# A change to a kernel

A Trainium2 kernel in raw Bass. Each change is traced through the code before it is run; then its result is given, and at the end why.

## The inputs

From the reference program:

~~~python
D_MODEL = 1024
BATCH = 1
SEQ = 512
DEPTH = 2
GRID_W = 64
CTX_LEN = 256
CONV_W = 1024
CONV_K = 3
N_HEADS = 8
N_KV_HEADS = 2
HEAD_DIM = 128
GROUP = N_HEADS // N_KV_HEADS
Q_BLOCK = 128
ROPE_THETA = 10000.0
ROPE_AXIS_DIM = HEAD_DIM // 2
ROPE_PAIRS = ROPE_AXIS_DIM // 2
ATTN_SCALE = HEAD_DIM ** -0.5
GLA_HEADS = 4
GLA_DK = D_MODEL // 2
GLA_DV = D_MODEL
GLA_DKH = GLA_DK // GLA_HEADS
GLA_DVH = GLA_DV // GLA_HEADS
GLA_RANK = 16
GLA_TAU = 16.0
GLA_CHUNK = 64
N_BRANCH = 3
EPS = 1e-6
IN_SPLITS = (CONV_W, CONV_W, CONV_W, CONV_W,
             N_HEADS * HEAD_DIM, N_KV_HEADS * HEAD_DIM, N_KV_HEADS * HEAD_DIM,
             N_HEADS * HEAD_DIM,
             GLA_DK, GLA_DK, GLA_DV, GLA_RANK, GLA_RANK, GLA_DV,
             N_BRANCH * D_MODEL)
IN_WIDTH = sum(IN_SPLITS)
DEPTH_2 = 1
HEAD_DIM_2 = 64
A_HEADS = 4
A_VDIM = 2 * HEAD_DIM_2
B_HEADS = 8
B_KV_HEADS = 2
B_WINDOW = 128
C_HEADS = 8
C_KV_HEADS = 2
CMP_BLOCK = 32
CMP_STRIDE = 16
CMP_HIDDEN = 256
def setup_inputs(seed=0):
    out = dict(first_inputs(seed))
    for name, value in second_inputs(seed + 1).items():
        if name != "x":
            out[name + "_2"] = value
    return out
def setup_inputs(seed=0):
    import zlib
    import numpy as np
    out = dict(_drawn_inputs(seed))
    spreads = {}
    factors = {'g_post': 3.087,
     'q_norm_g': 8.0,
     'k_norm_g': 8.0,
     'b_decay_fwd': 8.0,
     'b_decay_bwd': 8.0,
     'gla_norm_g': 7.551,
     'b_gate': 8.0,
     'sinks_2': 50.693,
     'qk_gain_2': 3.066,
     'diff_subln_2': 4.12}
    for name, (base, spread) in spreads.items():
        noise = np.random.default_rng([zlib.crc32(name.encode()), seed]).standard_normal(out[name].shape)
        drawn = base * np.exp(spread * noise) if base else spread * noise
        out[name] = __import__('jax').numpy.asarray(drawn.astype(out[name].dtype))
    for name, factor in factors.items():
        out[name] = (out[name] * factor).astype(out[name].dtype)
    return out
~~~

## The kernel

This version passes the check below. Parts that the changes do not touch are left out, as marked.

~~~python
from contextlib import ExitStack, contextmanager
import numpy as np
import concourse.bass as bass
from concourse import mybir
F32 = mybir.dt.float32
F32R = mybir.dt.float32r
ACT = mybir.ActivationFunctionType
ALU = mybir.AluOpType
AX = mybir.AxisListType
ds = bass.ds
P = 128
D = 1024
KT = D // P
LAT, CTX = 512, 256
ALL = LAT + CTX
LT, CT = LAT // P, CTX // P
# ... lines 17 to 36 left out
AQ, AK, AV = 0, 512, 1024
# ... lines 38 to 44 left out
NB2 = 31
BUCKETS = 32
TOE = LAT + P - 1
FF = 4096
R_BADA, R_GPRE, R_GPOST, R_CONV, R_GLAG, R_BG, R_QG, R_KG, R_C = 0, 24, 32, 40, 64, 66, 90, 91, 92
# ... lines 50 to 55 left out
def phases_to(name):
    return PHASES.index(name) + 1
S_GAIN, S_SUB, S_MIX, S_MLP = 0, 8, 9, 17
S_ROWS = 25
RING = 4
# ... lines 61 to 93 left out
    return np.concatenate([np.asarray(v, np.float32) for v in c.values()], axis=1)
# ... lines 95 to 102 left out
def constants2():
    dist = LAT - 1 - np.arange(TOE)
    n = np.maximum(dist, 0)
    nf = np.maximum(n, 1).astype(np.float32)
    large = 16 + (np.log(nf / np.float32(16)) / np.float32(np.log(128 / 16)) * 16).astype(np.int32)
    bucket = np.where(n < 16, n, np.minimum(large, BUCKETS - 1))
    out = np.zeros((P, 2 * (TOE + 1) + 2 * LT * 32), np.float32)
    for w, ok in enumerate((dist >= 0, (dist >= 0) & (dist < 128))):
# ... lines 111 to 117 stand in the diff
    m[:, 1, :, :NB2] = np.where(keep, 0, NEG)
    return out
class Steps:
    def __init__(self, eng, sem):
        self.eng, self.sem, self.base, self.k = eng, sem, 0, 0
    def __call__(self, ins):
        ins.then_inc(self.sem, 1)
        self.k += 1
    def settle(self):
        self.eng.wait_ge(self.sem, self.base + self.k)
    @contextmanager
    def loop(self, i, n, per):
        start = self.base + self.k
        self.base, self.k = start + i * per, 0
        yield
        assert self.k == per, (self.k, per)
        self.base, self.k = start + n * per, 0
class Turns:
    def __init__(self, size):
        self.size, self.k, self.add = size, 0, 0
# ... lines 138 to 141 left out
    def number(self):
        return self.k + self.add * self.size
    def next(self):
        self.k += 1
# ... lines 146 to 148 left out
    def loop(self, i, n, per):
        assert per % self.size == 0, per
        start = self.k
        self.add = i * (per // self.size)
        yield
        assert self.k == start + per, (self.k - start, per)
        self.k, self.add = start + n * per, 0
N_INPUTS = 3 + 10 * DEPTH + 5
def two_blocks(nc, a, out, stop=None):
    ctx = ExitStack()
    with ctx:
        def sb(name, shape):
            return ctx.enter_context(nc.sbuf_tensor(name, shape, F32))
        def sem(name):
            return ctx.enter_context(nc.semaphore(name))
# ... lines 164 to 172 left out
        def as_part(x):
            at = x.offset
# ... lines 175 to 190 left out
        stage, zz = sb("stage", [P, ALL]), sb("zz", [P, 2, ALL])
# ... lines 192 to 215 left out
        ident, ones, blk, anti, rot = (const(n) for n in ("ident", "ones", "blk", "anti", "rot"))
# ... lines 217 to 277 left out
        cmask = con2[:, 2 * (TOE + 1):].rearrange("p (k t c) -> p k t c", k=2, t=LT)
        vA = take_con(LT, 512)
        vB, vS, vW = (take_con(LT, P) for _ in range(3))
        y2 = take(12, LAT, at=0)
        acc2 = acc
        kB, kS, kW = take(LAT, at=base), take(LAT), take(LAT)
        gates = take(LT, 24)
        kc = take(64)
        vc = take(2, 64)
        lam, sinkb = small[:, 50:54], small[:, 54:62]
        stat2 = small[:, 64:96].rearrange("p (a b) -> p a b", a=4)
        n2sq, n2ln, n2rs, n2raw = take(LAT), take(LAT), take(LAT), take(LAT)
        assert used[0] >= base + 4 * ALL
        base2 = used[0]
# ... lines 292 to 297 left out
        w1v = take(16, 256, at=base2)
        tk = take(2, LAT, at=4096)
        posrow = take(2, P)
        pos = take(2, 16)
        tpos = take(2, 2 * NB2, 16)
# ... lines 303 to 315 stand in the diff
        h3 = take(KT, LAT)
        ob = take(LT, D, at=0)
        def parts(hi, lo):
            return as_part(hi), as_part(lo)
        roundA = rounded.rearrange("p (f n) -> p f n", f=KT)
        round2 = rounded.rearrange("p (f n) -> p f n", f=12)
        hP = parts(xT[:], hT[:])
# ... lines 323 to 329 left out
        def bank(b, n=512):
            return ps[:, b * 512:b * 512 + n]
# ... lines 332 to 336 left out
        w_used = sem("w_used")
        w_rounded, w_split = sem("w_rounded"), sem("w_split")
# ... lines 339 to 343 left out
        phase, inputs_in, out_done = sem("phase"), sem("inputs_in"), sem("out_done")
# ... lines 345 to 361 left out
        zf_tanh, zz_done = sem("zf_tanh"), sem("zz_done")
        gin_landed, acc_made = [sem(f"gin_landed{s}") for s in range(4)], sem("acc_made")
        relb_ready = sem("relb_ready")
        in2, tab2_turned, rows_done, rows_kept = sem("in2"), sem("tab2_turned"), sem("rows_done"), sem("rows_kept")
# ... lines 366 to 390 stand in the diff
            if isinstance(j, int):
# ... lines 392 to 398 stand in the diff
            return [(0, LAT)] + ([(LAT, ALL)] if n == ALL else [])
        def gla_units(l):
            fwd = [4, 5, 0, 1, 2, 3]
            bwd = [5, 4, 3, 2, 1, 0]
# ... lines 403 to 419 left out
        GLA_FILL = [[6, 6, 6, 6], [7, 6, 6, 5]]
        GLA_PLACES = [[12, 12, 12, 12], [13, 12, 12, 12]]
        def gla_fillers(l, i):
            gates = [(2, f) for f in range(KT)] + [(0, f) for f in range(KT)]
            first = sum(GLA_FILL[l][:i]) - 2 * i
            mine = gates[first:first + GLA_FILL[l][i] - 2]
            return [(None, 2 * i), (None, 2 * i + 1)] + mine
        def fill_edges(l, i):
            steps, places = KT * GLA_FILL[l][i], GLA_PLACES[l][i]
# ... lines 429 to 442 left out
        def _(sp):
            tiles = Turns(RING)
            def load(src, kt=KT, m=P):
                if not (isinstance(tiles.number(), int) and tiles.number() < RING):
                    sp.wait_ge(w_used, tiles.number() + 1 - RING)
                v = src.rearrange("(k p) m -> p k m", p=P)
                s = tiles.slot()
                for h in (64, 0):
                    sp.dma_start(ring[h:h + 64, s, 0:kt, 0:m], v[h:h + 64]).then_inc(w_landed[s], 16)
                tiles.next()
            def rows(dst, r, src, c0=0):
# ... lines 454 to 572 left out
            sp.dma_start(sinkb, a["sinks_2"].to_broadcast([P, 8])).then_inc(in2, 16)
            keep_x(LAT, KT)
            for c in (AV + 2 * P, AV + 3 * P, BV, CKV + 3 * P, BK, CKV + 2 * P, CKV + 4 * P, CKV + 5 * P):
                load(w[:, c:c + P])
            load(w[:, CG:CG + 24], m=24)
            def load_halves(c, i):
                sp.wait_ge(w_used, tiles.number() + 1 - RING)
# ... lines 580 to 599 stand in the diff
                    for s in range(2):
                        load(w[:, ds(i * 256 + MG2 + b * D + s * P, P)])
                        src = wbr[:, ds(i * 256 + s * P, P)]
                        if b == 0:
                            load(src, 4)
                        else:
                            sp.wait_ge(w_used, tiles.number() + 1 - RING)
# ... lines 607 to 627 left out
        def _(pool):
            tiles, splits = Turns(RING), Turns(RING)
            v = nc.gpsimd
            def split(kt=KT, m=P):
                s, h = tiles.slot(), splits.slot()
                pool.wait_ge(w_landed[s], tiles.earlier() * 32 + 32)
                pool.wait_ge(w_used, tiles.number() + 1 - RING)
                raw = ring[:, s, 0:kt, 0:m]
                hi = rounded_tile(h)[:, 0:kt, 0:m]
                v.tensor_tensor(hi, raw, ones[:, 0:m].unsqueeze(1).to_broadcast([P, kt, m]), ALU.mult).then_inc(w_rounded, 1)
                pool.wait_ge(w_rounded, splits.number() + 1)
                v.tensor_tensor(ringR[:, s, 0:kt, 0:m], raw, hi.bitcast(F32), ALU.subtract).then_inc(w_split, 1)
# ... lines 640 to 670 left out
        def _(pe):
            tiles, uses, splits = Turns(RING), Turns(2), Turns(RING)
# ... lines 673 to 679 left out
            def all_read():
                for s in range(2):
                    pe.wait_ge(pair_free[s], uses.uses_of(s))
# ... lines 683 to 686 left out
            def this_tile():
                return rounded_tile(splits.slot()), ringR[:, tiles.slot()]
# ... lines 689 to 693 left out
            def product_of_parts(o, w, x, first, last):
                mm(o, w[0], x[0], first, False)
                mm(o, w[0], x[1], False, False)
                return mm(o, w[1], x[0], False, last)
# ... lines 698 to 845 left out
                    def turn(t, free):
                        pe.wait_ge(prob_done, u0 + t + 1)
                        pe.wait_ge(*free)
                        for s in range(NT if t < LT else CT):
                            x = nc.tensor.transpose(bank(4, 1024)[:, s * P:(s + 1) * P],
                                                    prob[:, t % 2, s * P:(s + 1) * P], ident)
                        x.then_inc(turned, 1)
# ... lines 853 to 1016 left out
            def block_norm_mm(c, m, n=LAT):
                pe.wait_ge(sq2_ready, c + 1)
                pe.wait_ge(rs2_ready, c)
                mm(bank(3, n), m, n2sq[:, 0:n], True, True).then_inc(ms2_done, 1)
# ... lines 1021 to 1041 left out
            for kv in range(2):
                nc.tensor.transpose(bank(6 + kv, 16), posrow[0:16, kv], ident[0:16, 0:16]).then_inc(tab2_turned, 1)
# ... lines 1044 to 1062 left out
            pe.wait_ge(hid_ready, 4)
            for g in range(2):
                for k in range(2):
                    o = k * 62 + g * NB2
                    last = mm(bank(2)[0:NB2, g * 64:(g + 1) * 64], hid[:, 1, o:o + NB2], w2v[:, k], k == 0, k == 1)
# ... lines 1068 to 1148 stand in the diff
            for b in range(3):
                with pe.Fori(0, KT // 2) as i, tiles.loop(i, KT // 2, 4), uses.loop(i, KT // 2, 4), splits.loop(i, KT // 2, 4):
                    for s in range(2):
                        turned_tile(hP, LAT)
                        pe.wait_ge(part_lo, parts_made[0])
# ... lines 1154 to 1162 left out
            with pe.Fori(0, 4) as i, tiles.loop(i, 4, 8), uses.loop(i, 4, 2):
                for _ in range(2):
                    pe.wait_ge(pair_free[uses.slot()], uses.earlier())
                    for f in range(4):
# ... lines 1167 to 1170 left out
                        last.then_inc(w_used, 1)
# ... lines 1172 to 1184 left out
        def _(act):
# ... lines 1186 to 1188 left out
            def do(o, i, f, **kw):
                return nc.scalar.activation(o, i, f, **kw)
            def phase_end(name):
                act.drain().then_inc(phase, 1)
                ends[0] += 3
                act.wait_ge(phase, ends[0])
                return name == stop
            def product():
                act.wait_ge(w_used, tiles.number() + 1)
                return uses.slot()
            def release(ins):
                ins.then_inc(pair_free[uses.slot()], 1)
                skip()
            def skip(n=1):
                for _ in range(n):
                    tiles.next()
                    uses.next()
# ... lines 1206 to 1208 left out
            def inverse_root(dst, lnbuf, src, count, sem_read=None):
                ins = do(lnbuf, src, ACT.Ln, scale=1.0 / count, bias=eps)
                if sem_read is None:
                    own(ins)
                    own.settle()
                else:
                    ins.then_inc(sem_read[0], 1)
                    act.wait_ge(*sem_read)
                return do(dst, lnbuf, ACT.Exp, scale=-0.5)
# ... lines 1218 to 1316 left out
                    def exp(t):
                        w = ALL if t < LT else CTX
                        act.wait_ge(max_done, u0 + t + 1)
                        do(bank(6, w), bank(6, w), ACT.Exp, scale=HD ** -0.5, bias=stat[:, t % 2, 1:2],
                           accum_out=stat[:, t % 2, 2:3]).then_inc(exp_done, 1)
# ... lines 1322 to 1463 left out
            def square2(c, src, n=LAT):
                act.wait_ge(ms2_done, c)
                do(n2sq[:, 0:n], src, ACT.Square).then_inc(sq2_ready, 1)
            def root2(c, count, n=LAT):
                act.wait_ge(ms2_done, c + 1)
                act.wait_ge(n2_ready, c)
                inverse_root(n2rs[:, 0:n], n2ln[:, 0:n], bank(3, n), count).then_inc(rs2_ready, 1)
# ... lines 1471 to 1473 left out
            def keep(c, src):
                act.wait_ge(n2_ready, c)
                return do(n2raw, src, ACT.Copy)
            def normed2(c):
                p = product()
                square2(c, bank(2 * p))
                release(keep(c, bank(2 * p)))
                root2(c, 64)
# ... lines 1482 to 1503 left out
            for kv in range(2):
                act.wait_ge(hid_done, kv + 1)
                do(hx[:, 2 * kv, 0:124], bank(6 - 2 * kv, 124), ACT.Copy).then_inc(hx_ready, 1)
                act.wait_ge(gelu_arg, kv + 1)
                do(hx[:, 2 * kv + 1, 0:124], hx[:, 2 * kv + 1, 0:124], ACT.Tanh, scale=GELU).then_inc(gelu_tanh, 1)
            act.wait_ge(hid_done, 3)
            square2(3, bank(0, 2 * NB2), 2 * NB2)
            root2(3, 64, 2 * NB2)
            act.wait_ge(hid_done, 4)
# ... lines 1513 to 1564 stand in the diff
            for b in range(3):
                with act.Fori(0, KT // 2) as i, tiles.loop(i, KT // 2, 4), uses.loop(i, KT // 2, 4):
                    for s in range(2):
                        p = product()
# ... lines 1569 to 1592 left out
            for t in range(LT):
                act.wait_ge(out_turned, t + 1)
                do(ob[:, t], pair(uses.slot(), 1024), ACT.Copy).then_inc(out_copied, 1)
# ... lines 1596 to 1598 left out
        def _(dve):
# ... lines 1600 to 1603 left out
            def phase_end(name):
                dve.drain().then_inc(phase, 1)
                ends[0] += 3
                dve.wait_ge(phase, ends[0])
                return name == stop
            def stt(o, a0, s, a1, op0, op1):
                return v.scalar_tensor_tensor(out=o, in0=a0, scalar=s, in1=a1, op0=op0, op1=op1)
            def product():
                dve.wait_ge(w_used, tiles.number() + 1)
                return uses.slot()
            def release(ins):
                ins.then_inc(pair_free[uses.slot()], 1)
                skip()
            def skip(n=1):
                for _ in range(n):
                    tiles.next()
                    uses.next()
            def all_read():
                for s in range(2):
                    dve.wait_ge(pair_free[s], uses.uses_of(s))
# ... lines 1624 to 1660 left out
            for l in range(DEPTH):
# ... lines 1662 to 1724 left out
                    def maximum(t):
                        w = ALL if t < LT else CTX
                        st = stat[:, t % 2]
                        dve.wait_ge(scores_done, u0 + t + 1)
                        own(v.reduce_max(st[:, 0:1], bank(6, w), AX.X))
                        own.settle()
                        v.tensor_scalar(st[:, 1:2], st[:, 0:1], -HD ** -0.5, None, ALU.mult).then_inc(max_done, 1)
# ... lines 1732 to 1924 left out
                for f in range(KT):
                    own(v.tensor_tensor(y[:, f, 0:n], y[:, f, 0:n], rs[:, 0:n], ALU.mult))
                    own.settle()
                    for k, (lo, hi) in enumerate(spans(n)):
                        ins = stt(xT[:, f, lo:hi], y[:, f, lo:hi], gpost[:, f, k:k + 1], xT[:, f, lo:hi], ALU.mult, ALU.add)
# ... lines 1930 to 1946 left out
            scol = par2[:, S_SUB:S_SUB + 1]
            own(v.tensor_scalar(scol, scol, 1.0 - LAM0, None, ALU.mult))
            dve.wait_ge(in2, 64)
            for k in range(2):
                own(v.tensor_tensor(lamp, lamb[:, 128 * k:128 * k + 64], lamb[:, 128 * k + 64:128 * k + 128], ALU.mult))
                own.settle()
                v.tensor_reduce(lam[:, k:k + 1], lamp, AX.X, ALU.add).then_inc(lam_sum, 1)
                dve.wait_ge(lam_sum, k + 1)
            normed_h(S_MIX, hP)
            def normed_tile(c, dst, gain):
                dve.wait_ge(rs2_ready, c + 1)
                stt(dst, n2raw, gain, n2rs, ALU.mult, ALU.mult).then_inc(n2_ready, 1)
            def gain(g):
                return par2[:, S_GAIN + g:S_GAIN + g + 1]
# ... lines 1961 to 1972 left out
            for kv in range(2):
                for g in range(2):
                    dve.wait_ge(tk_twice, 2 * kv + g + 1)
                    for r in range(2):
                        half = slice(r * 64, (r + 1) * 64)
                        src = bank(2 * kv + g)[half]
                        win = bass.AP(src.tensor, src.offset + r, [list(src.ap[0]), [16, NB2], [2, 16]])
                        ins = v.tensor_tensor(tpos[half, kv, g * NB2:(g + 1) * NB2], win,
                                              pos[half, kv].unsqueeze(1).to_broadcast([64, NB2, 16]), ALU.add)
                        if (g, r) == (1, 1):
                            ins.then_inc(hid_ready, 1)
# ... lines 1984 to 1986 left out
            for kv in range(2):
# ... lines 1988 to 1996 left out
                own(stt(u_, u_, 1.0, x_, ALU.add, ALU.mult))
                own.settle()
                v.tensor_scalar(hid[:, kv, 0:124], u_, 0.5, None, ALU.mult).then_inc(hid_ready, 1)
            dve.wait_ge(rs2_ready, 4)
# ... lines 2001 to 2077 stand in the diff
            for b in range(3):
                with dve.Fori(0, KT // 2) as i, tiles.loop(i, KT // 2, 4), uses.loop(i, KT // 2, 4), \
                        own.loop(i, KT // 2, 2):
                    for s in range(2):
                        skip()
# ... lines 2083 to 2114 left out
            with dve.Fori(0, 4) as i, tiles.loop(i, 4, 8), uses.loop(i, 4, 2):
                for s in range(2):
                    for _ in range(3):
                        tiles.next()
                    dve.wait_ge(w_used, tiles.number() + 1)
# ... lines 2120 to 2125 left out
def kernel(**inputs):
# ... lines 2127 to 2131 left out
    arrays, args = {}, {}
    given = dict(inputs, con=constants(), con2=constants2())
    for name, value in given.items():
        v = _np.ascontiguousarray(value)
        arrays[f"in_{name}"] = v
        args[name] = nc.dram_tensor(f"in_{name}", v.shape, _mybir.dt.from_np(v.dtype), kind="ExternalInput").ap()
# ... lines 2138 to 2142 left out
~~~

## The check

Each version is built for the chip and then run in the instruction-level simulator with its race detector on. The run must end, and the outputs must be finite and agree with the reference within bounds. A version can fail by a data race, a semaphore race, a deadlock, NaN or inf, wrong values, a read of memory that it has not written, or a refusal by the build. The simulator fills memory that was never written with NaN and refuses most reads of bytes that still belong to an earlier tile.

## Change 1, to the kernel above

~~~diff
--- before.py
+++ after.py
@@ -111,7 +111,7 @@
         b = np.where(ok, bucket, BUCKETS)
         out[b, w * (TOE + 1) + np.arange(TOE)] = 1
     t = np.arange(LAT)
-    keep = (np.arange(NB2)[None] * 16 + 31 <= t[:, None]).reshape(LT, P, NB2).transpose(1, 0, 2)
+    keep = (np.arange(NB2)[None] * 16 + 31 <= t[:, None]).reshape(LT, P, NB2)[:, ::-1].transpose(1, 0, 2)
     base = 2 * (TOE + 1)
     m = out[:, base:].reshape(P, 2, LT, 32)
     m[:, 0, :, :NB2] = keep
@@ -303,13 +303,14 @@
         w2k, w2v = take(2, P), take(2, 64)
         hid = take(2, 128)
         hx = take(4, 128)
-        qt_ = take(4, LAT, at=base2)
-        wb = take(5, LAT)
-        prob2 = take(4, LAT)
+        qt_ = take(2, 4, LAT, at=base2)
+        wb = take(2, 5, LAT)
+        prob2 = take(3, LAT)
+        pTcmp = take(LAT)
         assert used[0] <= more
-        vAh = take(LT, P, at=KT * ALL)
-        pT2 = take(2, LT, LAT)
-        pTcmp = take(LAT)
+        pT2 = take(3 * LT, LAT, at=KT * ALL)
+        rawA, sqA, rsA = stage[:, 0:LAT], zz[:, 0, 0:LAT], zz[:, 1, 0:LAT]
+        nsink = sb("nsink", [P, 8])[:]
         tha2, tmp2 = take(LAT, at=base2), take(LAT)
         U = take(FF // P, LAT, at=0)
         rl = take(LAT)
@@ -366,25 +367,45 @@
         rows_mm, lam_sum, w1_in, hid_ready, hid_done = (sem(n) for n in ("rows_mm", "lam_sum", "w1_in", "hid_ready", "hid_done"))
         tk_twice = sem("tk_twice")
         hx_ready, gelu_arg, gelu_tanh = sem("hx_ready"), sem("gelu_arg"), sem("gelu_tanh")
-        bias_in, sq2_ready, ms2_done, rs2_ready = sem("bias_in"), sem("sq2_ready"), sem("ms2_done"), sem("rs2_ready")
+        bias_even, bias_odd = sem("bias_even"), sem("bias_odd")
+        sq2_ready, ms2_done, rs2_ready = sem("sq2_ready"), sem("ms2_done"), sem("rs2_ready")
         n2_ready, scores2, max2, exp2 = sem("n2_ready"), sem("scores2"), sem("max2"), sem("exp2")
         prob2_ready, turned2, pT2_ready, pv2 = sem("prob2_ready"), sem("turned2"), sem("pT2_ready"), sem("pv2")
+        sqA_ready, msA_done, rsA_ready, nA_ready = sem("sqA_ready"), sem("msA_done"), sem("rsA_ready"), sem("nA_ready")
+        fill_kept, gates_turned = sem("fill_kept"), sem("gates_turned")
         o2_read, relu_ready, out_turned, out_copied = sem("o2_read"), sem("relu_ready"), sem("out_turned"), sem("out_copied")
         rows_dram = nc.dram_tensor("bias_rows", [20, TOE + 1], F32).ap()
         heads2, turns2 = [], 0
-        for kind, g, subs in (("A", 0, ("c0", "c1")), ("B", 0, ("b",)), ("B", 1, ("b",)),
-                              ("C", 0, ("sel", "win", "cmp")), ("C", 1, ("sel", "win", "cmp"))):
-            for qt in range(LT):
+        for i in range(4):
+            pT_use = 7 * i
+            for kind, g, subs in (("A", 0, ("c",)), ("B", 0, ("b",)), ("B", 1, ("b",)),
+                                  ("C", 0, ("sel", "win", "cmp")), ("C", 1, ("sel", "win", "cmp"))):
                 for sub in subs:
-                    lo = max(qt - 1, 0) * P if kind == "B" else 0
-                    w = NB2 if sub == "cmp" else (qt + 1) * P - lo
-                    tn = None if sub == "c0" else turns2
-                    turns2 += tn is not None
-                    heads2.append(dict(kind=kind, g=g, qt=qt, sub=sub, lo=lo, w=w, turn=tn,
-                                       end=qt == LT - 1 and sub == subs[-1]))
-        NS2 = len(heads2)
+                    for qt in range(LT):
+                        lo = max(qt - 1, 0) * P if kind == "B" else 0
+                        w = NB2 if sub == "cmp" else (qt + 1) * P - lo
+                        for part in ("c0", "c1") if sub == "c" else (sub,):
+                            heads2.append(dict(i=i, kind=kind, g=g, qt=qt, sub=part, lo=lo, w=w, turn=turns2,
+                                               use=None if sub == "cmp" else pT_use))
+                        turns2 += 1
+                    pT_use += sub != "cmp"
+        NS2 = len(heads2) // 4
         NORM0 = 4
-        LEAD = 3
+        VALUES_AT = [("A", 0, 8, 2), ("B", 0, 17, 2), ("B", 1, 19, 2), ("C", 0, 28, 3), ("C", 1, 40, 3)]
+        PV_BEFORE = {("A", "c1"): (-1, 4), ("B", 0): (0, 0), ("B", 1): (0, 0), ("sel", 0): (0, 1), ("win", 0): (0, 2),
+                     ("sel", 1): (0, 3), ("win", 1): (0, 4), ("cmp", 0): (0, 0), ("cmp", 1): (0, 4)}
+        def values_before(u):
+            at, k = PV_BEFORE[("A", "c1") if u["kind"] == "A" else ("B", u["g"]) if u["kind"] == "B" else (u["sub"], u["g"])]
+            return max((u["i"] + at) * 5 + k, 0)
+        FILL_AT = [2, 3, 4, 5, 6, 6, 7, 7]
+        def fill_event(c, i):
+            return NORM0 + 4 * (i + 1) + c
+        def turned_round(x):
+            dims = [list(d) for d in x.ap]
+            assert dims[-1] == [1, P]
+            return bass.AP(x.tensor, x.offset + P - 1, dims[:-1] + [[-1, P]])
+        def pT_slot(use):
+            return use % 3 * LT
         def mm(o, l, r, first, last):
             return nc.tensor.matmul(o, l, r, start=first, stop=last)
         def row(buf, j, lo=0, hi=None):
@@ -392,7 +413,7 @@
                 return buf[:, j, lo:hi]
             return buf[:, ds(j, 1), lo:hi].rearrange("p a n -> p (a n)")
         def score_bank(n, w):
-            return bank((6, 7, 0, 2)[n % 4], w)
+            return bank((6, 7, 0, 3)[n % 4], w)
         def col(buf, j):
             return buf[:, j:j + 1] if isinstance(j, int) else buf[:, ds(j, 1)]
         def spans(n):
@@ -580,20 +601,22 @@
                 s = tiles.slot()
                 for g in (1, 0):
                     sp.dma_start(ring[:, s, :, g * 64:(g + 1) * 64],
-                                 w[:, ds(i * 64 + c + g * 256, 64)].rearrange("(k p) m -> p k m", p=P))\
+                                 w[:, i * 64 + c + g * 256:i * 64 + c + g * 256 + 64].rearrange("(k p) m -> p k m", p=P))\
                         .then_inc(w_landed[s], 16)
                 tiles.next()
             sp.wait_ge(rows_kept, 48)
-            with sp.Fori(0, 4) as i, tiles.loop(i, 4, 4):
-                load(w[:, ds(i * P + AQ, P)])
-                load(w[:, ds(i * P + AK, P)])
+            for i in range(4):
+                load(w[:, i * P + AQ:i * P + AQ + P])
+                load(w[:, i * P + AK:i * P + AK + P])
                 load_halves(BQ, i)
                 load_halves(CQ2, i)
-                sp.wait_ge(phase, 3 * phases_to("cmp"))
-                sp.wait_ge(scores2, i * NS2)
-                for k in (4, 3, 2, 1, 0):
-                    r = rows_dram[ds(i + 4 * k, 1), 0:LAT]
-                    sp.dma_start(wb[:, k], bass.AP(r.tensor, r.offset, [[1, P], [1, LAT]])).then_inc(bias_in, 16)
+                if i == 0:
+                    sp.wait_ge(phase, 3 * phases_to("cmp"))
+                if i > 1:
+                    sp.wait_ge(max2, (i - 1) * NS2)
+                for k in range(5):
+                    r = rows_dram[i + 4 * k:i + 4 * k + 1, 0:LAT]
+                    sp.dma_start(wb[:, i % 2, k], bass.AP(r.tensor, r.offset, [[1, P], [1, LAT]])).then_inc(bias_odd if i % 2 else bias_even, 16)
             for b in range(3):
                 wbr = a["w_branch_2"][0, b]
                 with sp.Fori(0, KT // 2) as i, tiles.loop(i, KT // 2, 4):
@@ -1068,81 +1091,108 @@
             last.then_inc(hid_done, 1)
             if phase_end("cmp"):
                 return
-            with pe.Fori(0, 4) as i, tiles.loop(i, 4, 4), uses.loop(i, 4, 4), splits.loop(i, 4, 4):
-                c0 = i * 5 + NORM0
-                s0, t0 = i * NS2, i * turns2
-                pe.wait_ge(exp2, i * NS2)
-                for c in range(4):
-                    turned_tile(hP, LAT)
-                    if c:
-                        block_norm_mm(c0 + (c - 1), blk)
-                block_norm_mm(c0 + 3, blk)
-                pe.wait_ge(n2_ready, c0 + 4)
-                pe.wait_ge(bias_in, i * 80 + 80)
-                def scores(n):
-                    u = heads2[n]
-                    b = score_bank(n, u["w"])
-                    pe.wait_ge(exp2, s0 + max(n - 3, 0))
-                    g, q0 = u["g"] * 64, u["qt"] * P
-                    if u["kind"] == "A":
-                        g = 64 * (u["sub"] == "c1")
-                        q, k = qt_[g:g + 64, 0, q0:q0 + P], qt_[g:g + 64, 1]
-                    elif u["kind"] == "B":
-                        q, k = qt_[g:g + 64, 2, q0:q0 + P], kB[g:g + 64]
-                    else:
-                        q, k = qt_[g:g + 64, 3, q0:q0 + P], (kW if u["sub"] == "win" else kS)[g:g + 64]
-                    if u["sub"] == "cmp":
-                        mm(b, q, kc[g:g + 64, u["g"] * NB2:(u["g"] + 1) * NB2], True, False)
-                        mm(b, ident, cmask[:, 1, u["qt"], 0:NB2], False, True).then_inc(scores2, 1)
-                    else:
-                        slot = {"A": 0, "B": 1, "C": 3}[u["kind"]] + u["g"]
-                        mm(b, q, k[:, u["lo"]:u["lo"] + u["w"]], True, False)
-                        mm(b, anti, wb[:, slot, LAT - u["w"]:LAT], False, True).then_inc(scores2, 1)
-                def turn(n):
-                    u = heads2[n]
-                    tn = u["turn"]
-                    if tn is None:
-                        return
-                    pe.wait_ge(prob2_ready, t0 + tn + 1)
-                    pe.wait_ge(pT2_ready, t0 + (tn - 1) if tn else i * turns2)
-                    src = prob2[:, (n - 1 if u["kind"] == "A" else n) % 4]
-                    if u["sub"] == "cmp":
-                        last = nc.tensor.transpose(bank(4 + tn % 2)[0:NB2, 0:P], src[:, 0:NB2], ident)
-                    else:
-                        for k in range(u["w"] // P):
-                            last = nc.tensor.transpose(bank(4 + tn % 2)[:, k * P:(k + 1) * P], src[:, k * P:(k + 1) * P], ident)
-                    last.then_inc(turned2, 1)
-                def values(n):
-                    u = heads2[n]
-                    g = u["g"] * 64
-                    pe.wait_ge(pT2_ready, t0 + u["turn"] + 1)
-                    pe.wait_ge(o2_read, i * 3 + {"A": 0, "B": 1, "C": 2}[u["kind"]])
-                    if u["kind"] == "A":
-                        for s in range(LT):
-                            last = mm(bank(1)[:, s * P:], vAh[:, s], pT2[:, 0, s, s * P:], s == 0, s == LT - 1)
-                    elif u["kind"] == "B":
-                        for t in range(LT):
-                            for s in range(max(t - 1, 0), t + 1):
-                                last = mm(bank(1)[g:g + 64, t * P:(t + 1) * P], vB[:, s, g:g + 64],
-                                          pT2[:, 0, s, t * P:(t + 1) * P], s == max(t - 1, 0), s == t)
-                    else:
-                        for s in range(LT):
-                            mm(bank(1)[g:g + 64, s * P:], vS[:, s, g:g + 64], pT2[:, 0, s, s * P:], s == 0, False)
-                            mm(bank(1)[g:g + 64, s * P:], vW[:, s, g:g + 64], pT2[:, 1, s, s * P:], False, False)
-                        last = mm(bank(1)[g:g + 64, :], vc[0:NB2, u["g"]], pTcmp[0:NB2], False, True)
+            for c in range(4):
+                turned_tile(hP, LAT)
+                if c:
+                    block_norm_mm(NORM0 + c - 1, blk)
+            block_norm_mm(NORM0 + 3, blk)
+            all_read()
+            fill_steps = [0]
+            def scores(n):
+                u = heads2[n]
+                b, qs = score_bank(n, u["w"]), qt_[:, u["i"] % 2]
+                pe.wait_ge(prob2_ready, max(n - 3, 0))
+                pe.wait_ge(n2_ready, NORM0 + 4 * u["i"] + {"A": 2, "B": 3, "C": 4}[u["kind"]])
+                g, q0 = u["g"] * 64, u["qt"] * P
+                if u["kind"] == "A":
+                    g = 64 * (u["sub"] == "c1")
+                    q, k = qs[g:g + 64, 0, q0:q0 + P], qs[g:g + 64, 1]
+                elif u["kind"] == "B":
+                    q, k = qs[g:g + 64, 2, q0:q0 + P], kB[g:g + 64]
+                else:
+                    q, k = qs[g:g + 64, 3, q0:q0 + P], (kW if u["sub"] == "win" else kS)[g:g + 64]
+                k = kc[g:g + 64, u["g"] * NB2:(u["g"] + 1) * NB2] if u["sub"] == "cmp" else k[:, u["lo"]:u["lo"] + u["w"]]
+                mm(b, q, k, True, True).then_inc(scores2, 1)
+            def turn(n):
+                u = heads2[n]
+                if u["sub"] == "c0":
+                    return
+                tn = u["turn"]
+                pe.wait_ge(prob2_ready, n + 1)
+                pe.wait_ge(pT2_ready, max(tn - 1, 0))
+                src = prob2[:, tn % 3]
+                if u["sub"] == "cmp":
+                    last = nc.tensor.transpose(bank(4 + tn % 2)[0:NB2, 0:P], src[:, 0:NB2], ident)
+                else:
+                    for k in range(u["w"] // P):
+                        last = nc.tensor.transpose(bank(4 + tn % 2)[:, k * P:(k + 1) * P], src[:, k * P:(k + 1) * P], ident)
+                last.then_inc(turned2, 1)
+            def values(i, kind, g, step, per):
+                mine = [u for u in heads2 if u["i"] == i and u["kind"] == kind and u["g"] == g]
+                at = [pT_slot(u["use"]) for u in mine if u["qt"] == 0 and u["use"] is not None]
+                rows = slice(g * 64, g * 64 + 64)
+                if step == 0:
+                    pe.wait_ge(pT2_ready, mine[-1]["turn"] + 1)
+                    pe.wait_ge(o2_read, i * 3 + {"A": 0, "B": 1, "C": 2}[kind])
+                    if kind == "B":
+                        pe.wait_ge(rsA_ready, i + 1)
+                steps = []
+                if kind == "A":
+                    for s in range(LT):
+                        steps.append([(bank(1)[:, s * P:], vA[:, s, i * P:(i + 1) * P], pT2[:, at[0] + s, s * P:],
+                                       s == 0, s == LT - 1)])
+                elif kind == "B":
+                    for t in range(LT):
+                        steps.append([(bank(1)[rows, t * P:(t + 1) * P], vB[:, s, rows], pT2[:, at[0] + s, t * P:(t + 1) * P],
+                                       s == max(t - 1, 0), s == t) for s in range(max(t - 1, 0), t + 1)])
+                else:
+                    for s in range(LT):
+                        steps.append([(bank(1)[rows, s * P:], vS[:, s, rows], pT2[:, at[0] + s, s * P:], s == 0, False)])
+                        steps.append([(bank(1)[rows, s * P:], vW[:, s, rows], pT2[:, at[1] + s, s * P:], False, False)])
+                    steps.append([(bank(1)[rows, :], vc[0:NB2, g], pTcmp[0:NB2], False, True)])
+                for args in sum(steps[step * per:(step + 1) * per], []):
+                    last = mm(*args)
+                if (step + 1) * per >= len(steps):
                     last.then_inc(pv2, 1)
-                for n in range(LEAD):
-                    scores(n)
-                for n in range(NS2):
-                    if n + LEAD < NS2:
-                        scores(n + LEAD)
-                    ended = n > 0 and heads2[n - 1]["end"]
-                    if ended:
-                        values(n - 1)
+            def fill(i):
+                at, k = divmod(fill_steps[0], KT)
+                if k == 0:
+                    pe.wait_ge(w_split, splits.number() + 1)
+                    pe.wait_ge(rs2_ready, fill_event(at % 4, i))
+                w = this_tile()
+                last = product_of_parts(bank(2), [t[:, k] for t in w], [x[:, k, 0:LAT] for x in hP], k == 0, k == KT - 1)
+                if k == KT - 1:
+                    last.then_inc(w_used, 1)
+                    tiles.next()
+                    splits.next()
+                fill_steps[0] += 1
+            mm(bank(1, 96), anti, gates.rearrange("p t m -> p (t m)"), True, True).then_inc(gates_turned, 1)
+            pe.wait_ge(n2_ready, NORM0 + 4)
+            for n in range(3):
+                scores(n)
+            for n in range(4 * NS2 + 3):
+                i, m = divmod(n, NS2)
+                if n + 3 < 4 * NS2:
+                    scores(n + 3)
+                if n < 4 * NS2:
                     turn(n)
-                    if ended and heads2[n - 1]["kind"] == "A":
-                        block_norm_mm(c0 + 4, ones)
-                values(NS2 - 1)
+                for kind, g, first, per in VALUES_AT:
+                    j, o = divmod(n - first, NS2)
+                    count = 2 if kind != "C" else 3
+                    if 0 <= j < 4 and o < count:
+                        values(j, kind, g, o, per)
+                if i < 3:
+                    for _ in range(FILL_AT.count(m % 10)):
+                        fill(i)
+                    if m % 10 == 8:
+                        c = fill_event(m // 10, i)
+                        pe.wait_ge(fill_kept, 4 * i + m // 10 + 1)
+                        pe.wait_ge(sq2_ready, c + 1)
+                        mm(bank(2), blk, n2sq, True, True).then_inc(ms2_done, 1)
+                if i < 4 and m == 13:
+                    pe.wait_ge(sqA_ready, i + 1)
+                    pe.wait_ge(o2_read, 3 * i + 1)
+                    mm(bank(1), ones, sqA, True, True).then_inc(msA_done, 1)
             if phase_end("heads"):
                 return
             parts_made[0] += 12
@@ -1513,52 +1563,56 @@
             own(do(vc[0:NB2], bank(2)[0:NB2, 0:128].rearrange("p (g d) -> p g d", g=2), ACT.Copy))
             if phase_end("cmp"):
                 return
-            with act.Fori(0, 4) as i, tiles.loop(i, 4, 4), uses.loop(i, 4, 4), own.loop(i, 4, 2 * LT + 5):
-                c0 = i * 5 + NORM0
-                s0, t0 = i * NS2, i * turns2
-                for c in range(4):
-                    normed2(c0 + c)
-                def exp(n):
-                    u = heads2[n]
-                    st = stat2[:, n % 4]
-                    act.wait_ge(max2, s0 + n + 1)
-                    before = [x["turn"] for x in heads2[:max(n - 2, 0)] if x["turn"] is not None] if n >= 4 else []
-                    if n >= 4 and heads2[n - 4]["turn"] is not None and heads2[n - 3]["turn"] is not None:
-                        before = before[:-1]
-                    act.wait_ge(turned2, t0 + (before[-1] + 1) if before else i * turns2)
-                    if u["kind"] == "B":
-                        own(do(st[:, 4:5], st[:, 6:7], ACT.Exp))
-                    do(prob2[:, n % 4, 0:u["w"]], score_bank(n, u["w"]), ACT.Exp, bias=st[:, 1:2],
-                       accum_out=st[:, 2:3]).then_inc(exp2, 1)
-                heads_done = [0]
-                def copy(n):
-                    u = heads2[n]
-                    tn = u["turn"]
-                    if tn is None:
-                        return
-                    act.wait_ge(turned2, t0 + tn + 1)
-                    act.wait_ge(pv2, i * 5 + heads_done[0])
-                    q0 = u["qt"] * P
-                    if u["sub"] == "cmp":
-                        ins = do(pTcmp[0:NB2, q0:q0 + P], bank(4 + tn % 2)[0:NB2, 0:P], ACT.Copy)
-                    else:
-                        k0, k1 = u["lo"] // P, u["lo"] // P + u["w"] // P
-                        ins = do(pT2[:, int(u["sub"] == "win"), k0:k1, q0:q0 + P],
-                                 bank(4 + tn % 2, u["w"]).rearrange("p (s q) -> p s q", q=P), ACT.Copy)
-                    ins.then_inc(pT2_ready, 1)
-                exp(0)
-                for n in range(NS2):
-                    if n + 1 < NS2:
-                        exp(n + 1)
-                    copy(n)
-                    if n and heads2[n - 1]["end"] and heads2[n - 1]["kind"] == "A":
-                        root2(c0 + 4, P)
-                    if heads2[n]["end"]:
-                        heads_done[0] += 1
-                        if heads2[n]["kind"] == "A":
-                            act.wait_ge(pv2, i * 5 + 1)
-                            square2(c0 + 4, bank(1))
-                            keep(c0 + 4, bank(1)).then_inc(o2_read, 1)
+            for c in range(4):
+                normed2(NORM0 + c)
+            def exp(n):
+                u = heads2[n]
+                st = stat2[:, n % 4]
+                act.wait_ge(max2, n + 1)
+                if u["kind"] == "B":
+                    sink = sinkb[:, u["i"] + 4 * u["g"]:u["i"] + 4 * u["g"] + 1]
+                    own(do(st[:, 4:5], sink, ACT.Exp, bias=st[:, 1:2]))
+                b = score_bank(n, u["w"])
+                do(b, b, ACT.Exp, scale=-1.0, bias=st[:, 1:2], accum_out=st[:, 2:3]).then_inc(exp2, 1)
+            def copy(n):
+                u = heads2[n]
+                if u["sub"] == "c0":
+                    return
+                tn = u["turn"]
+                act.wait_ge(turned2, tn + 1)
+                act.wait_ge(pv2, values_before(u))
+                q0 = u["qt"] * P
+                if u["sub"] == "cmp":
+                    ins = do(turned_round(pTcmp[0:NB2, q0:q0 + P]), bank(4 + tn % 2)[0:NB2, 0:P], ACT.Copy)
+                else:
+                    k0 = pT_slot(u["use"]) + u["lo"] // P
+                    ins = do(turned_round(pT2[:, k0:k0 + u["w"] // P, q0:q0 + P]),
+                             bank(4 + tn % 2, u["w"]).rearrange("p (s q) -> p s q", q=P), ACT.Copy)
+                ins.then_inc(pT2_ready, 1)
+            exp(0)
+            exp(1)
+            for n in range(4 * NS2):
+                i, m = divmod(n, NS2)
+                if n + 2 < 4 * NS2:
+                    exp(n + 2)
+                copy(n)
+                c = fill_event(m // 10, i)
+                if i < 3 and m % 10 == 7:
+                    product()
+                    square2(c, bank(2))
+                    keep(c, bank(2)).then_inc(fill_kept, 1)
+                    tiles.next()
+                if i < 3 and m % 10 == 9:
+                    act.wait_ge(ms2_done, c + 1)
+                    inverse_root(n2rs, n2ln, bank(2), 64).then_inc(rs2_ready, 1)
+                if m == 11:
+                    act.wait_ge(pv2, 5 * i + 1)
+                    act.wait_ge(nA_ready, i)
+                    do(sqA, bank(1), ACT.Square).then_inc(sqA_ready, 1)
+                    do(rawA, bank(1), ACT.Copy).then_inc(o2_read, 1)
+                if m == 14:
+                    act.wait_ge(msA_done, i + 1)
+                    inverse_root(rsA, rsA, bank(1), P).then_inc(rsA_ready, 1)
             if phase_end("heads"):
                 return
             round_rows(y2P, y2, LAT)
@@ -2001,77 +2055,84 @@
             stt(kc[:, 0:62], bank(0, 62), par2[:, S_GAIN + 5:S_GAIN + 6], n2rs[:, 0:62], ALU.mult, ALU.mult).then_inc(n2_ready, 1)
             if phase_end("cmp"):
                 return
-            own2 = sum(1 + {"c0": 2, "c1": 2, "b": 3, "sel": 1, "win": 1, "cmp": 2}[u["sub"]] for u in heads2)
-            with dve.Fori(0, 4) as i, tiles.loop(i, 4, 4), uses.loop(i, 4, 4), \
-                    own.loop(i, 4, own2 + 1):
-                c0 = i * 5 + NORM0
-                s0, t0 = i * NS2, i * turns2
-                dve.wait_ge(pv2, i * 5)
-                own(v.tensor_scalar(vAh, vA[:, :, ds(i * P, P)], 1.0, None, ALU.mult))
-                for c, g in enumerate((0, 1, 2, 4)):
-                    normed_tile(c0 + c, qt_[:, c], gain(g))
-                skip(4)
-                def maximum(n):
-                    u = heads2[n]
-                    st = stat2[:, n % 4]
-                    dve.wait_ge(scores2, s0 + n + 1)
+            def normed_query(c, dst, g, which):
+                if which == 1:
+                    return normed_tile(c, dst, g)
+                dve.wait_ge(rs2_ready, c + 1)
+                blocks = [x.rearrange("p (t q) -> p t q", q=P) for x in (dst, n2raw, n2rs)]
+                stt(turned_round(blocks[0]), blocks[1], g, blocks[2], ALU.mult, ALU.mult).then_inc(n2_ready, 1)
+            own(v.tensor_scalar(nsink, sinkb, -1.0, None, ALU.mult))
+            for c, g in enumerate((0, 1, 2, 4)):
+                normed_query(NORM0 + c, qt_[:, 0, c], gain(g), c)
+            skip(4)
+            for _ in range(12):
+                tiles.next()
+            dve.wait_ge(gates_turned, 1)
+            own(v.tensor_copy(gates, bank(1, 96).rearrange("p (t m) -> p t m", m=24)))
+            def maximum(n):
+                u = heads2[n]
+                st = stat2[:, n % 4]
+                dve.wait_ge(scores2, n + 1)
+                if n % NS2 == 0:
+                    dve.wait_ge(bias_odd if u["i"] % 2 else bias_even, u["i"] // 2 * 80 + 80)
+                own.settle()
+                least = nsink[:, u["i"] + 4 * u["g"]:u["i"] + 4 * u["g"] + 1] if u["kind"] == "B" else 3e38
+                slot = {"A": 0, "B": 1, "C": 3}[u["kind"]] + u["g"]
+                bias = cmask[:, 1, u["qt"], 0:NB2] if u["sub"] == "cmp" else wb[:, u["i"] % 2, slot, LAT - u["w"]:LAT]
+                b = score_bank(n, u["w"])
+                v.tensor_tensor_reduce(out=b, in0=b, in1=bias, scale=-1.0, scalar=least, op0=ALU.add, op1=ALU.min,
+                                       accum_out=st[:, 1:2]).then_inc(max2, 1)
+            def normalise(n):
+                u = heads2[n]
+                st, tn = stat2[:, n % 4], u["turn"]
+                e, pr = score_bank(n, u["w"]), prob2[:, tn % 3, 0:u["w"]]
+                dve.wait_ge(exp2, n + 1)
+                dve.wait_ge(turned2, max(tn - 2, 0))
+                if u["kind"] == "B":
+                    own(v.tensor_tensor(st[:, 2:3], st[:, 2:3], st[:, 4:5], ALU.add))
                     own.settle()
-                    own(v.reduce_max(st[:, 0:1], score_bank(n, u["w"]), AX.X))
+                own(v.reciprocal(st[:, 3:4], st[:, 2:3]))
+                own.settle()
+                share = st[:, 3:4]
+                if u["sub"] == "c0" or u["kind"] == "B":
+                    ins = v.tensor_scalar(pr, e, share, None, ALU.mult)
+                elif u["sub"] == "c1":
+                    own(v.tensor_tensor(st[:, 5:6], share, lam[:, 0:1], ALU.mult))
                     own.settle()
-                    if u["kind"] == "B":
-                        sink = sinkb[:, ds(i + 4 * u["g"], 1)]
-                        own(v.tensor_scalar(st[:, 1:2], st[:, 0:1], sink, -1.0, ALU.max, ALU.mult))
+                    dve.wait_ge(prob2_ready, n)
+                    ins = stt(pr, e, st[:, 5:6], pr, ALU.mult, ALU.add)
+                else:
+                    k = {"cmp": 0, "sel": 1, "win": 2}[u["sub"]]
+                    o = u["i"] * 3 + 12 * u["g"] + k
+                    gate = gates[:, u["qt"], o:o + 1]
+                    if u["sub"] == "cmp":
+                        own(v.tensor_tensor(st[:, 5:6], share, gate, ALU.mult))
                         own.settle()
-                        ins = v.tensor_scalar(st[:, 6:7], st[:, 1:2], sink, None, ALU.add)
+                        ins = stt(pr, e, st[:, 5:6], cmask[:, 0, u["qt"], 0:NB2], ALU.mult, ALU.mult)
                     else:
-                        ins = v.tensor_scalar(st[:, 1:2], st[:, 0:1], -1.0, None, ALU.mult)
-                    ins.then_inc(max2, 1)
-                def normalise(n):
-                    u = heads2[n]
-                    st = stat2[:, n % 4]
-                    pr = prob2[:, n % 4, 0:u["w"]]
-                    dve.wait_ge(exp2, s0 + n + 1)
-                    if u["kind"] == "B":
-                        own(v.tensor_tensor(st[:, 2:3], st[:, 2:3], st[:, 4:5], ALU.add))
-                        own.settle()
-                    own(v.reciprocal(st[:, 3:4], st[:, 2:3]))
-                    own.settle()
-                    if u["sub"] == "c0":
-                        own(v.tensor_scalar(pr, pr, st[:, 3:4], None, ALU.mult))
-                        return
-                    if u["sub"] == "c1":
-                        own(v.tensor_tensor(st[:, 5:6], st[:, 3:4], lam[:, 0:1], ALU.mult))
-                        own.settle()
-                        p0 = prob2[:, (n - 1) % 4, 0:u["w"]]
-                        ins = stt(p0, pr, st[:, 5:6], p0, ALU.mult, ALU.add)
-                    elif u["kind"] == "B":
-                        ins = v.tensor_scalar(pr, pr, st[:, 3:4], None, ALU.mult)
-                    else:
-                        k = {"cmp": 0, "sel": 1, "win": 2}[u["sub"]]
-                        gate = gates[:, u["qt"], ds(i * 3 + 12 * u["g"] + k, 1)]
-                        if u["sub"] == "cmp":
-                            own(v.tensor_tensor(st[:, 5:6], st[:, 3:4], gate, ALU.mult))
-                            own.settle()
-                            ins = stt(pr, pr, st[:, 5:6], cmask[:, 0, u["qt"], 0:NB2], ALU.mult, ALU.mult)
-                        else:
-                            ins = v.tensor_scalar(pr, pr, st[:, 3:4], gate, ALU.mult, ALU.mult)
-                    ins.then_inc(prob2_ready, 1)
-                def outputs(n):
-                    u = heads2[n]
-                    if u["kind"] == "A":
-                        normed_tile(c0 + 4, row(y2, i), scol)
-                    elif u["g"] == 1:
-                        nh = sum(x["end"] for x in heads2[:n + 1])
-                        dve.wait_ge(pv2, i * 5 + nh)
-                        v.tensor_copy(row(y2, i + (4 if u["kind"] == "B" else 8)), bank(1)).then_inc(o2_read, 1)
-                maximum(0)
-                for n in range(NS2):
-                    if n + 1 < NS2:
-                        maximum(n + 1)
-                    normalise(n)
-                    if n >= 2 and heads2[n - 2]["end"]:
-                        outputs(n - 2)
-                outputs(NS2 - 1)
+                        ins = v.tensor_scalar(pr, e, share, gate, ALU.mult, ALU.mult)
+                ins.then_inc(prob2_ready, 1)
+            def copy_out(i, values, at):
+                dve.wait_ge(pv2, 5 * i + values)
+                v.tensor_copy(row(y2, at + i), bank(1)).then_inc(o2_read, 1)
+            maximum(0)
+            maximum(1)
+            for n in range(4 * NS2):
+                i, m = divmod(n, NS2)
+                if n + 2 < 4 * NS2:
+                    maximum(n + 2)
+                normalise(n)
+                if m % 10 == 2 and n > 2 and (m > 2 or i < 4) and n // 10 - 1 < 12:
+                    j, c = divmod(n // 10 - 1, 4)
+                    normed_query(fill_event(c, j), qt_[:, (j + 1) % 2, c], gain((0, 1, 2, 4)[c]), c)
+                if m == 17:
+                    dve.wait_ge(rsA_ready, i + 1)
+                    stt(row(y2, i), rawA, scol, rsA, ALU.mult, ALU.mult).then_inc(nA_ready, 1)
+                if m == 22:
+                    copy_out(i, 3, 4)
+                if m == 4 and i:
+                    copy_out(i - 1, 5, 8)
+            copy_out(3, 5, 8)
             if phase_end("heads"):
                 return
             keep_rest(y2P, y2, LAT)
~~~

### Trace

1. The diff, hunk by hunk.
 - constants2: `keep` is reversed inside each 128-query block.
 - Layout: `qt_` and `wb` get two slots, `prob2` three, and `pTcmp` moves. `vAh` goes, and `pT2` becomes 12 rows of 512 at `KT * ALL`. `stage` and `zz` are aliased, and `nsink` is new.
 - Lists: `bias_even/odd`, the `*A_*` semaphores, `fill_kept` and `gates_turned` are new. `heads2` spans all four i, and new schedules appear. `score_bank` uses 6, 7, 0, 3.
 - SP: its loop is unrolled, with new guards on `wb`.
 - PE: scores take no bias, values are spread over steps, projections are filled into bank 2, and gates are turned through bank 1.
 - ACT: exp runs in place in PSUM and copies are reversed.
 - DVE: the bias is added and the minimum taken in one instruction, and `normalise` writes `prob2`.

2. Counts. Per i: A 8, B 4+4, C 12+12, so `NS2` = 40, with 36 turns and 7 `pT_use`. `pv2` rises 5 per i and `o2_read` 3.

3. Is the reversal consistent? `wb` row p holds the bias of query 127-p, which is what `anti` used to undo. Now `turned_round` writes Q with offset +127, step -1, so score row p is query 127-p. K (`which == 1`) is not turned. `keep[:, ::-1]` matches, and `cmask[:, 0]` and `cmask[:, 1]` both come from it. Gates are multiplied by `anti` per block and copied back. After the transpose, columns are reversed queries, and the copies write them back through `turned_round`. The order is restored once, with A, B and C alike.

4. Is the softmax sign right? With out = -(s + bias) and minimum against `least`, st1 = -max, or -max(sink, max) for B because `nsink` = -sink. ACT then computes exp(-out + st1) and exp(sink + st1). This takes `scale` to multiply the sum before the reduction, the evident meaning of the call. Only in0 is in PSUM, out is fp32 PSUM, so the PSUM page's one-PSUM-input and 4-byte rules hold.

5. Score banks. `scores(n)` waits `prob2_ready >= n-3`, which is normalise(n-4), the last reader of that bank; every normalise increments, c0 included. For n=3, bank 3 was the norm bank; `n2_ready >= 8` closes it. Bank 0 is covered by `all_read()`. The Trainium skill's PSUM page makes two engines in one bank × quadrant an error; the chain scores → max → exp → normalise → scores keeps each bank to one engine at a time.

6. `prob2[tn % 3]`: normalise waits `turned2 >= tn-2`, meaning turn tn-3 is finished. c1 waits `prob2_ready >= n`, so c0's write has landed. Transpose bank 4+tn%2: `pT2_ready >= tn-1` covers copy tn-2. Stat slot n%4: maximum(n) follows scores(n), which follows normalise(n-4).

7. pT slots, use % 3. Use 7i (A) replaces 7(i-1)+4, the window of C0: `(-1, 4)` gives 5(i-1)+4. B0 and B1 replace C1's two: 5i. sel0 replaces A: 5i+1. win0 replaces B0: 5i+2. sel1 replaces B1: 5i+3. win1 replaces sel0: 5i+4. For `pTcmp`, cmp0 needs 5i and cmp1 needs 5i+4. Every entry agrees.

8. Can those waits close a circle? win0 copies at m=20; B0's values run at PE steps 17, 18. sel0 at 16 needs A's at 8, 9. win1 at 32 needs C0's at 28 to 30. The next A at n=40 needs the same. The next B0 at n=48 needs C1's, at 40 to 42. `o2_read`: C0 at 28 needs 3i+2, given by DVE m=22 after B1's values at 20. A at n=48 needs 3, given by DVE n=44. The tail runs to n=162, where C1 of i=3 has its third step. All suppliers precede.

9. Bank 1. Gates: DVE copies them out with `own`, settled in maximum(0), long before values at n=8. A: ACT reads, then `ones` is written at m=13 after `sqA_ready` and `o2_read >= 3i+1`. ACT reads that at m=14, and B waits `rsA_ready`. rawA, sqA and rsA are reused only after `nA_ready >= i`. C0 and C1 use different quadrants, each with its own start. Closed.

10. Fills. Eight steps per ten, one tile: for i=0, c=0 at m=2..7, then `w_used`. ACT m=7 squares and keeps; PE m=8 waits `fill_kept` 1 and `sq2_ready` 9 and writes bank 2. ACT m=9 reads it, giving `rs2_ready` 9. DVE n=12 writes `qt_`. PE's next fill at m=12 waits `rs2_ready >= 9`. Last of i=0: DVE n=42, event 11, `n2_ready` 12; scores(56) waits 12. scores(40) needs 10, given at n=22. The last trip, n=122, is j=2, c=3, and n=132 is shut out by `< 12`.

11. Does writing `qt_` slot 0 at n=52 race with i=0's scores? DVE has by then passed maximum(54), so `scores2 >= 55` covers all forty. n2raw and n2rs are overwritten only after `n2_ready >= c` in `keep`.

12. `wb`: i=2 overwrites slot 0 after `max2 >= 40`; i=3 waits 80. i=1 follows the cmp phase wait in the same SP stream. Splitting even and odd matters because, by the DMA page, two DMAs in flight on one semaphore can fill each other's count. Here 80 on `bias_odd` can come only from i=1, and i=3's DMAs start after i=1's maxima.

13. Turns. PE: 4 `turned_tile` plus 12 fills advancing tiles and splits, uses 4. ACT: 4 plus 12 `tiles.next()`. DVE: `skip(4)` plus 12. All 16 tiles and 4 uses, so the later `loop` alignments hold. SP's ring waits for i=2 are met by the fills of i=0, and those do not need SP's later loads.

14. Space. From `base2` the sum is 4096 + 5120 + 1536 + 512 = 11264 words against 6656 before; `more` is in left-out lines. `pT2` ends at 6144 + 6144 = 12288, before 10752, with the neighbour above unseen. Exactly `2 * KT * ALL` suggests a fit. The norm events now end at 20 instead of 24; whether later lines use that count is also left out.

15. Weighing. No printed line yields a fault. The riskiest access is the copy into the three rotating pT slots, closed by `act.wait_ge(pv2, values_before(u))`. What remains open is the left-out space limit and later event counts. The forecast is a pass.

Verdict before the run: it passes the check (chance of passing: 77 in 100).

### Result

The version passed the check. It also gave the right result on a Trainium2 chip.

## Why change 1 passed

A near version failed with a semaphore race:

~~~text
SemaphoreRace: DVE (I-25457) waits for semaphore $201 bias_in >= 80, which can be met by SP (I-1146) (incremented it to 16), SP (I-1147) (incremented it to 32), SP (I-1148) (incremented it to 48), SP (I-1149) (incremented it to 64), SP (I-1150) (incremented it to 80) and also by SP (I-1163) (incremented it to 96), SP (I-1164) (incremented it to 112), SP (I-1165) (incremented it to 128), SP (I-1166) (incremented it to 144), SP (I-1167) (incremented it to 160): on hardware the wait may pass after either.
~~~

From that version to this one:

~~~diff
--- before.py
+++ after.py
@@ -368,5 +368,6 @@
         tk_twice = sem("tk_twice")
         hx_ready, gelu_arg, gelu_tanh = sem("hx_ready"), sem("gelu_arg"), sem("gelu_tanh")
-        bias_in, sq2_ready, ms2_done, rs2_ready = sem("bias_in"), sem("sq2_ready"), sem("ms2_done"), sem("rs2_ready")
+        bias_even, bias_odd = sem("bias_even"), sem("bias_odd")
+        sq2_ready, ms2_done, rs2_ready = sem("sq2_ready"), sem("ms2_done"), sem("rs2_ready")
         n2_ready, scores2, max2, exp2 = sem("n2_ready"), sem("scores2"), sem("max2"), sem("exp2")
         prob2_ready, turned2, pT2_ready, pv2 = sem("prob2_ready"), sem("turned2"), sem("pT2_ready"), sem("pv2")
@@ -616,5 +617,5 @@
                 for k in range(5):
                     r = rows_dram[i + 4 * k:i + 4 * k + 1, 0:LAT]
-                    sp.dma_start(wb[:, i % 2, k], bass.AP(r.tensor, r.offset, [[1, P], [1, LAT]])).then_inc(bias_in, 16)
+                    sp.dma_start(wb[:, i % 2, k], bass.AP(r.tensor, r.offset, [[1, P], [1, LAT]])).then_inc(bias_odd if i % 2 else bias_even, 16)
             for b in range(3):
                 wbr = a["w_branch_2"][0, b]
@@ -2074,5 +2075,5 @@
                 dve.wait_ge(scores2, n + 1)
                 if n % NS2 == 0:
-                    dve.wait_ge(bias_in, u["i"] * 80 + 80)
+                    dve.wait_ge(bias_odd if u["i"] % 2 else bias_even, u["i"] // 2 * 80 + 80)
                 own.settle()
                 least = nsink[:, u["i"] + 4 * u["g"]:u["i"] + 4 * u["g"] + 1] if u["kind"] == "B" else 3e38
~~~

The easiest place to break was the bias load. With the SP loop unrolled and `wb` given two slots, the five DMAs of i=1 need no guard beyond the one under `if i == 0`, so they can be in flight beside those of i=0. Each adds 16, so five make 80.

In the near version both groups counted on `bias_in`, and DVE waited for `u["i"] * 80 + 80`. The message shows that wait at 80, with SP I-1146 to I-1150 taking it to 80 and I-1163 to I-1167, likely i=1's five, taking it on to 160. Increments of the second group could therefore stand in for missing ones of the first, and DVE could read a `wb` row not yet landed. The Trainium skill's DMA page states this rule: two DMAs in flight sharing a semaphore can fill each other's count.

Here `.then_inc(bias_odd if i % 2 else bias_even, 16)` separates neighbouring groups. Groups of one parity are kept apart by `sp.wait_ge(max2, (i - 1) * NS2)`: i=2 waits for 40 and i=3 for 80. By then DVE has passed `bias_even` 80 or `bias_odd` 80, since maximum(0) or maximum(40) comes after that wait. The waits at 160 for i=2 and i=3 then have one source each.

The trace in hindsight. The forecast was right. Step 12 decided it: it names the shared count and the parity split. Its "can come only from i=1" holds by the guard `max2 >= 80`.

Step 10 holds when recounted: PE's fill at m=12 waits `rs2_ready >= 9`, and scores(56), kind C at m=16, waits `NORM0 + 4 + 4` = 12, which event 11 at n=42 gives.

Step 14 rested on left-out lines: the limit `more`, what lies above `pT2`, and later event counts. The pass settles these doubts for the build and simulator.

Step 4 took the meaning of `scale` in `tensor_tensor_reduce` as a guess; the right result supports it.

To carry over. When a change double-buffers a DMA destination so that two groups of loads can be in flight, check that each group in flight counts on its own semaphore, and that reuse of that semaphore is ordered after its earlier wait or after the increments which that wait counted.
